# A change to a kernel

A Trainium2 kernel in Tile. Each change is traced through the code before it is run; then its result is given, and at the end why.

## The inputs

From the reference program:

~~~python
D_MODEL = 1024
BATCH = 1
SEQ = 1024
DEPTH = 1
CHUNK = 64
Q_BLOCK = 128
MIX_WIDTH = D_MODEL
GLA_WIDTH = MIX_WIDTH // 2
DSA_WIDTH = MIX_WIDTH - GLA_WIDTH
GLA_HEADS = 4
GLA_DV = GLA_WIDTH // GLA_HEADS
GLA_DK = GLA_DV // 2
GLA_QK = GLA_HEADS * GLA_DK
GLA_LOWRANK = 16
GLA_TAU = 16.0
DSA_HEADS = 8
DSA_DH = DSA_WIDTH // DSA_HEADS
IDX_HEADS = 8
IDX_DIM = 64
TOPK_MAX = 256
D_FF = 2816
LN_EPS = 1e-5
RMS_EPS = 1e-6
DEEPNORM_ALPHA = (2.0 * DEPTH) ** 0.25
DEEPNORM_BETA = (8.0 * DEPTH) ** -0.25
IN_SPLITS = (GLA_QK, GLA_QK, GLA_WIDTH, GLA_WIDTH, GLA_LOWRANK,
             DSA_WIDTH, DSA_WIDTH, DSA_WIDTH, IDX_HEADS * IDX_DIM, IDX_DIM, IDX_HEADS)
IN_TOTAL = 2 * GLA_QK + 2 * GLA_WIDTH + GLA_LOWRANK + 3 * DSA_WIDTH + IDX_HEADS * IDX_DIM + IDX_DIM + IDX_HEADS
kernel_name = "hymba_gla_dsa_macaron_deepnorm"
_drawn_inputs = setup_inputs
def setup_inputs(seed: int = 0) -> dict:
    key = jax.random.key(seed)
    ks = jax.random.split(key, 17)
    nrm = lambda k, shape, fan_in, gain=1.0: jax.random.normal(k, shape, jnp.float32) * (gain * fan_in ** -0.5)
    return {
        "x": jax.random.normal(ks[0], (BATCH, SEQ, D_MODEL), jnp.float32),
        "w_in": nrm(ks[1], (DEPTH, D_MODEL, IN_TOTAL), D_MODEL),
        "w_gla_a2": nrm(ks[2], (DEPTH, GLA_LOWRANK, GLA_QK), GLA_LOWRANK),
        "b_gla_a": 0.1 * jax.random.normal(ks[3], (DEPTH, GLA_QK), jnp.float32),
        "gla_norm_g": 1.0 + 0.02 * jax.random.normal(ks[4], (DEPTH, GLA_DV), jnp.float32),
        "w_out": nrm(ks[5], (DEPTH, MIX_WIDTH, D_MODEL), MIX_WIDTH, DEEPNORM_BETA),
        "ffn1_w_gu": nrm(ks[6], (DEPTH, D_MODEL, 2 * D_FF), D_MODEL),
        "ffn1_w_down": nrm(ks[7], (DEPTH, D_FF, D_MODEL), D_FF, DEEPNORM_BETA),
        "ffn2_w_gu": nrm(ks[8], (DEPTH, D_MODEL, 2 * D_FF), D_MODEL),
        "ffn2_w_down": nrm(ks[9], (DEPTH, D_FF, D_MODEL), D_FF, DEEPNORM_BETA),
        "ln1_g": 1.0 + 0.02 * jax.random.normal(ks[10], (DEPTH, D_MODEL), jnp.float32),
        "ln1_b": 0.02 * jax.random.normal(ks[11], (DEPTH, D_MODEL), jnp.float32),
        "ln2_g": 1.0 + 0.02 * jax.random.normal(ks[12], (DEPTH, D_MODEL), jnp.float32),
        "ln2_b": 0.02 * jax.random.normal(ks[13], (DEPTH, D_MODEL), jnp.float32),
        "ln3_g": 1.0 + 0.02 * jax.random.normal(ks[14], (DEPTH, D_MODEL), jnp.float32),
        "ln3_b": 0.02 * jax.random.normal(ks[15], (DEPTH, D_MODEL), jnp.float32),
    }
def setup_inputs(seed=0):
    import zlib
    import numpy as np
    out = dict(_drawn_inputs(seed))
    spreads = {}
    factors = {'b_gla_a': 6.666,
     'gla_norm_g': 24.136,
     'ln2_g': 2.863,
     'ln2_b': 2.716,
     'ln3_g': 8.246,
     'ln3_b': 8.229}
    for name, (base, spread) in spreads.items():
        noise = np.random.default_rng([zlib.crc32(name.encode()), seed]).standard_normal(out[name].shape)
        drawn = base * np.exp(spread * noise) if base else spread * noise
        out[name] = __import__('jax').numpy.asarray(drawn.astype(out[name].dtype))
    for name, factor in factors.items():
        out[name] = (out[name] * factor).astype(out[name].dtype)
    return out
~~~

## The kernel

This version passes the check below. Parts that the changes do not touch are left out, as marked.

~~~python
from contextlib import ExitStack, contextmanager
import concourse.bass as bass
import concourse.tile as tile
from concourse import mybir
from concourse.masks import make_identity
F32 = mybir.dt.float32
F32R = mybir.dt.float32r
BF16 = mybir.dt.bfloat16
F16 = mybir.dt.float16
I32 = mybir.dt.int32
U8 = mybir.dt.uint8
AF = mybir.ActivationFunctionType
ALU = mybir.AluOpType
PSUM = bass.MemoryType.PSUM
DRAM = bass.MemoryType.DRAM
P = 128
T = 1024
D = 1024
KD = D // P
FF = 2816
NF = FF // P
NB = T // P
HT = T // 2
HP = P // 2
TOPK = 256
ALPHA = 2.0**0.25
LN_EPS = 1e-5
RMS_EPS = 1e-6
NEG = -3.0e38
DROP = -(2.0**100)
RING = 6
# ... lines 32 to 37 stand in the diff
        self.pool = pool
        self.descs = []
        self.made = []
        self.spare = ()
        self.more = None
        self.turn = 0
    def add(self, view, loads, clear=False):
        self.descs.append((view, loads, clear))
        return len(self.descs) - 1
    def need(self, first, last, ring=RING):
        top = min(first + ring - 1, len(self.descs) - 1)
        assert last <= top
        while len(self.made) <= top:
            self._make(len(self.made))
    def _make(self, i):
        nc = self.nc
        view, loads, clear = self.descs[i]
        raw = self.raw(f"raw{i}")
        hi, lo = self.pair(i)
        if clear:
            nc.gpsimd.memset(raw, 0.0)
        for dst, src in loads:
            nc.sync.dma_start(dst(view(raw)), src)
        nc.scalar.activation(hi, raw, AF.Copy)
        if i in self.spare:
            for c in range(0, 1024, 256):
                nc.gpsimd.tensor_sub(lo[:, c : c + 256], raw[:, c : c + 256], hi[:, c : c + 256])
        else:
            nc.vector.tensor_sub(lo, raw, hi)
        self.made.append((view(hi), view(lo)))
    def get(self, i):
        return self.made[i]
    def raw(self, name):
        self.turn += 1
        pool = self.more if self.more and self.turn % 2 else self.pool
        return pool.tile([P, 1024], F32, tag="raw", name=name, bufs=2)
    def pair(self, name):
        return [
            self.pool.tile([P, 1024], F32R, tag=t, name=f"{t}{name}", bufs=RING) for t in ("whi", "wlo")
        ]
    def split(self, dst, src):
        hi, lo = dst
        self.nc.scalar.activation(hi, src, AF.Copy)
        self.nc.vector.tensor_sub(lo, src, hi)
def v_cols(t):
    return t.rearrange("p (k f) -> p k f", k=KD)
def v_rows(t):
    return t.rearrange("p (k f) -> p k f", k=2)
def v_flat(t):
    return t
def whole(v):
    return v
class Block:
    def __init__(self, ctx, tc, aps):
        self.ctx = ctx
        self.tc = tc
        self.nc = tc.nc
        self.a = aps
        nc = self.nc
        E = ctx.enter_context
        self.const = E(tc.tile_pool(name="const", bufs=1))
        self.small = E(tc.tile_pool(name="small", bufs=3))
        self.dram = E(tc.tile_pool(name="dram", bufs=1, space=DRAM))
        self.wpool = E(tc.tile_pool(name="wpool", bufs=1))
        edge = E(tc.tile_pool(name="edge", bufs=1, side="right"))
        edge.tile([P, 96], U8, name="edge")
        self.ps_pj = E(tc.tile_pool(name="ps_pj", bufs=2, space=PSUM))
        self.ps_tp = E(tc.tile_pool(name="ps_tp", bufs=2, space=PSUM))
        self.ident = self.const.tile([P, P], F32, name="ident")
        make_identity(nc, self.ident)
        self.neghalf = self.const.tile([P, 4], F32, name="neghalf")
        nc.gpsimd.memset(self.neghalf, -0.5)
# ... lines 110 to 116 left out
        self.turn = 0
# ... lines 118 to 120 left out
    def in_order(self, *engines):
        body = self.nc.cur_bb.bb.instructions
        last = body[-1]
        yield
        body = self.nc.cur_bb.bb.instructions
        start = next(k for k in reversed(range(len(body))) if body[k] is last) + 1
        prev = {}
        for i in body[start:]:
            if i.engine in (engines or (mybir.EngineType.PE,)) and i.name not in self.loose:
                if i.engine in prev:
                    self.tc.add_manual_dep(
                        i,
                        prev[i.engine].name,
                        mybir.DependencyInfo(mybir.DependencyClass.NoSync, mybir.DependencyReason.DATA),
                        reason="in_order",
                    )
                prev[i.engine] = i
    @contextmanager
    def any_order(self):
        last = self.nc.cur_bb.bb.instructions[-1]
        yield
        body = self.nc.cur_bb.bb.instructions
        start = next(k for k in reversed(range(len(body))) if body[k] is last) + 1
        self.loose.update(i.name for i in body[start:])
    @contextmanager
    def behind(self, first, engine):
        last = self.nc.cur_bb.bb.instructions[-1]
        yield
        body = self.nc.cur_bb.bb.instructions
        start = next(k for k in reversed(range(len(body))) if body[k] is last) + 1
        i = next(i for i in body[start:] if i.engine == engine)
        assert first.engine == engine
        self.tc.add_manual_dep(
            i,
            first.name,
            mybir.DependencyInfo(mybir.DependencyClass.NoSync, mybir.DependencyReason.DATA),
            reason="behind",
        )
# ... lines 159 to 168 left out
    def split_T(self, src, b, xT, k0=0, k1=KD, bank=None):
# ... lines 170 to 172 left out
        for g in range(k0, k1, 4):
            pool, tag, n = bank or (self.ps_tp, "tp", 2)
            pt = pool.tile([P, 4, P], F32, tag=tag, name=self.uid("tp"), bufs=n)
            for j in range(4):
                nc.tensor.transpose(pt[:, j, :], src[:, (g + j) * P : (g + j + 1) * P], self.ident)
# ... lines 178 to 187 left out
    def rsqrt(self, dst, src, n):
        self.nc.gpsimd.tensor_tensor(dst, src, self.neghalf[:, :n], ALU.pow)
    def bcast_row(self, pool, src, name):
        t = pool.tile([P, D], F32, tag=name, name=self.uid(name), bufs=1)
        self.tc.keep_in_program_order(self.nc.sync.dma_start(t, src.to_broadcast([P, D])))
# ... lines 193 to 202 left out
    def layer_norm(self, t, g_bc, b_bc, st, scale=1.0):
# ... lines 204 to 211 left out
        for c in range(2):
            cs = slice(c * 512, (c + 1) * 512)
            nc.vector.scalar_tensor_tensor(t[:, cs], t[:, cs], rs, b_bc[:, cs], ALU.mult, ALU.add)
    DOWN = (("A11", "11"), ("A12", "21"), ("S2", "T2"), ("S4", "22"), ("S1", "T1"), ("S3", "T3"), ("A22", "T4"))
    def two_sums(self, hl, first, second):
        for i, name in enumerate((first, second)):
            self.sums[name] = [t[:, 4 * i : 4 * i + 4, :] for t in hl]
    def turn_in(self, src, j, name):
        pt = self.ps_tp.tile([P, 4, P], F32, tag="tp", name=self.uid("tp"))
        for k in range(4):
            self.nc.tensor.transpose(pt[:, k, :], src[:, k * P : (k + 1) * P], self.ident)
        g, b = self.affine
        for k in range(4):
            r = 4 * (int(name[0]) - 1) + k
            self.nc.scalar.activation(
                src[:, k * P : (k + 1) * P], pt[:, k, :], AF.Identity, bias=b[:, r : r + 1], scale=g[:, r : r + 1]
            )
        self.split_turned(src, j, name)
    def split_turned(self, src, j, name):
        dst = [t[:, :, j * P : (j + 1) * P] for t in self.sums[name]]
        self.w.split(dst, src.rearrange("p (k t) -> p k t", k=4))
    def split_in(self, src, j, name):
        self.w.split([t[:, j, :] for t in self.sums[name]], src)
# ... lines 235 to 251 left out
    def plain_weights(self, r, between=None):
        out = {}
        for k, t in enumerate(r, 1):
            hl = [q.rearrange("p (k f) -> p k f", k=4) for q in self.w.pair(self.uid("q"))]
            if between:
                for j in range(4):
                    self.w.split([q[:, j, :] for q in hl], t[:, j, :])
                    between(4 * k - 4 + j)
            else:
                self.w.split(hl, t)
# ... lines 262 to 264 left out
    def quad_weights(self, r, out):
        G = self.nc.gpsimd
        a11, a21, a12, a22 = [t[:, :, f * P : (f + 1) * P] for t in r for f in range(2)]
        for srcs in ((("A11", a11), ("A12", a12)), (("A22", a22),)):
            hl = [t.rearrange("p (s k f) -> p s k f", s=2, k=4) for t in self.w.pair(self.uid("q"))]
            for i, (name, src) in enumerate(srcs):
                out[name] = [t[:, i] for t in hl]
                self.w.split(out[name], src)
# ... lines 273 to 277 left out
        for names, t in ((("S4", "S1"), r[1]), (("S2", "S3"), r[0])):
# ... lines 279 to 281 left out
            self.w.split(hl, t)
# ... lines 283 to 295 left out
    def bank(self, ps):
        pool, tag, n = ((ps, "y", 2), (ps, "z", 2), (self.ps_pj, "pj", 2))[self.turn % 3]
        self.turn += 1
# ... lines 299 to 332 left out
    def gate_up(self, w_gu, first, fills, ps, cp, h_dram, w_down, t_dram):
# ... lines 334 to 338 left out
            self.fill = list(items)
        def quad(g, i):
            a = {}
            w = self.quad_weights(self.quad_raw(w_gu, i * FF + 2 * g * P), a)
            next(w)
            return self.quad(a, w, ps, cp)
        def store(g, h, spare):
            a11, a12, a21, a22 = h
            s1, s2, s4 = spare
            V.tensor_add(s1, a12, a22)
            V.tensor_sub(s2, s1, a11)
            V.tensor_sub(a12, a11, a12)
            V.tensor_sub(s4, a21, s2)
            left = {"A11": a11, "A12": a21, "A22": a22, "S1": s1, "S2": s2, "S3": a12, "S4": s4}
            for m, (name, _) in enumerate(self.DOWN):
                nc.sync.dma_start(h_dram[g][m], left[name])
            for i in range(g - 2 if g < 6 else g - 1, g if g > 4 else g - 1):
                if i >= 0:
                    self.down_sums(w_down, t_dram, i)
        fill(fills[0])
        h = {}
        for c in "12":
            for i, a in enumerate(first):
                banks = [self.bank(ps) for _ in range(2)]
                for k in "12":
                    for j in range(4):
                        for f in range(2):
                            ends = [(k, j) == ("1", 0), (k, j) == ("2", 3)]
                            self.step_of(banks[f], a[f"A{f + 1}{k}"], k + c, j, *ends)
                for f in range(2):
                    if i == 0:
                        t = h[f, c] = self.c_tile(cp, "c")
                        nc.scalar.activation(t, banks[f], AF.Silu)
                    else:
                        V.tensor_mul(h[f, c], h[f, c], banks[f])
        fill(fills[1])
        begun = quad(1, 0)
        next(begun)
        assert not self.fill
        yield
        store(0, [h[f, c] for f in range(2) for c in "12"], [self.c_tile(cp, "s") for _ in range(3)])
        for g in range(1, NF // 2):
            prods = []
            for i in range(2):
                prods.append(list(begun or quad(g, i))[-1])
                begun = None
                if i == 0:
                    for t in prods[0]:
                        nc.scalar.activation(t, t, AF.Silu)
            for t, q in zip(*prods):
                V.tensor_mul(t, t, q)
            store(g, prods[0], prods[1][:3])
        self.down_sums(w_down, t_dram, NF // 2 - 1)
    def down_sums(self, w_down, t_dram, i):
        nc = self.nc
        G = nc.gpsimd
        r = []
        for j in range(2):
            t = self.w.raw(self.uid("rt"))
            f = 2 * i + j
            nc.sync.dma_start(t, w_down[f * P : (f + 1) * P, :])
            r.append(t)
        (b11, b12), (b21, b22) = [(t[:, :512], t[:, 512:]) for t in r]
        G.tensor_sub(b11, b12, b11)
        G.tensor_sub(b12, b22, b12)
        G.tensor_sub(b22, b22, b11)
        G.tensor_sub(b21, b21, b22)
        for j in range(2):
            nc.sync.dma_start(t_dram[i][j], r[j])
    def down(self, w_down, h_dram, t_dram, ps, load, after_block, after_all=None, ordered=None, room=None):
        nc = self.nc
        V = nc.vector
# ... lines 411 to 417 stand in the diff
            if name[0] == "T":
                j, c = {"T1": (0, 0), "T3": (0, 1), "T4": (1, 0), "T2": (1, 1)}[name]
                right = t_dram[i][j]
            else:
                j, c = [int(k) - 1 for k in name]
                f = 2 * i + j
                right = w_down[f * P : (f + 1) * P, :]
            if pool:
                hl = [pool.tile([P, 1024], F32R, tag=k, name=self.uid(k), bufs=more) for k in ("dhi", "dlo")]
                t = hl[1].bitcast(F32)
            else:
                t = self.w.raw(self.uid("rd"))
            nc.sync.dma_start(t[:, :HT], h_dram[i][m])
            nc.sync.dma_start(t[:, HT:], right[:, c * 512 : (c + 1) * 512])
# ... lines 432 to 437 stand in the diff
                made.append(prepare(*divmod(len(made), ng)))
# ... lines 439 to 447 stand in the diff
            lh, ll = [x[:, r * P : (r + 1) * P] for x in hl]
            wh, wl = [x[:, HT:][:, cols] for x in hl]
            bank = bank[:, cols]
            for n, (left, right) in enumerate(((lh, wh), (lh, wl), (ll, wh))):
                nc.tensor.matmul(bank, left, right, start=(i == 0 and n == 0), stop=(i == ng - 1 and n == 2))
        def res(c, y):
            V.scalar_tensor_tensor(c, c, 2.0 * ALPHA, y, ALU.mult, ALU.add)
        def inc(c, y):
            V.tensor_add(c, c, y)
        def stat(b, c):
            V.bn_stats(stats[b][:, c, :], acc[b][:, c * 512 : (c + 1) * 512])
        def finish(name, r, p):
            a1, a2 = [acc[r][:, c * 512 : (c + 1) * 512] for c in range(2)]
            b1, b2 = [acc[4 + r][:, c * 512 : (c + 1) * 512] for c in range(2)]
            if name == "A11":
                nc.scalar.activation(u[r], p, AF.Copy)
            elif name == "A12":
                res(a1, p)
            elif name == "S2":
                inc(u[r], p)
            elif name == "S4":
                res(a2, p)
            elif name == "S1":
                inc(a2, p)
                res(b2, p)
            elif name == "S3":
                inc(b2, p)
                res(b1, p)
            elif name == "A22":
                if room and r == 3:
                    for h, c in enumerate(halves):
                        if h:
                            p = self.ps_pj.tile([P, 512], F32, tag="pj", name=self.uid("pd"), bufs=2)
                        add_all(p, c)
                        inc(b1[:, c], p[:, c])
                        V.bn_stats(quarters[:, h, :], b1[:, c])
                    after_block(4 + r, acc, quarters)
                    return
                inc(b1, p)
                rest.append(lambda: (stat(4 + r, 0), after_block(4 + r, acc, stats[4 + r])))
                if not ordered:
                    rest.pop()()
        def follow(name, r):
            a1, a2 = [acc[r][:, c * 512 : (c + 1) * 512] for c in range(2)]
            b1, b2 = [acc[4 + r][:, c * 512 : (c + 1) * 512] for c in range(2)]
            if name == "A12":
                inc(a1, u[r])
                stat(r, 0)
            elif name == "S4":
                inc(a2, u[r])
            elif name == "S1":
                inc(b2, u[r])
                stat(r, 1)
                after_block(r, acc, stats[r])
            elif name == "S3":
                inc(b1, u[r])
                if room and r == 3:
                    for h, c in enumerate(halves):
                        V.bn_stats(quarters[:, 2 + h, :], b2[:, c])
                else:
                    stat(4 + r, 1)
        tail = more or 3
        halves = [slice(c, c + 256) for c in (0, 256)]
        quarters = self.small.tile([P, 4, 6], F32, tag="st4", name=self.uid("st4"), bufs=1) if room else None
        turns = [(b, k) for b in range(4) for k in (0, 4)] if after_all else []
        stats = [self.stats[:, b] for b in range(NB)]
        rest = []
        acc = None
        for m, (name, _) in enumerate(self.DOWN):
            pools = ((self.ps_tp, "tp"), (self.ps_pj, "pj")) if m % 2 else ((ps, "z"), (ps, "y"))
            out = [pool.tile([P, 512], F32, tag=t, name=self.uid("pd"), bufs=2) for pool, t in pools for _ in range(2)]
            ends = range(ng - (tail if m == last else 2), ng)
            pinned = ExitStack()
            if m == last and ordered:
                ordered.enter_context(self.in_order())
                pinned.enter_context(self.in_order(mybir.EngineType.Activation, mybir.EngineType.DVE))
            def add_all(bank, cols):
                for i in range(ng):
                    add(bank, 3, last, i, cols)
            if m == last and room:
                pinned.enter_context(self.in_order())
            for turn, grp in enumerate((range(0, 2), *([i] for i in range(2, ends[0])), ends)):
                upto(m * ng + grp[-1] + 3)
                if m in (3, 4) and turn % 2 == 0:
                    ahead()
                if grp is ends:
                    while turns and m == last:
                        after_all(*turns.pop(0), acc)
                    if not room:
                        pinned.close()
                for r in range(4):
                    for i in grp:
                        if not (room and m == last and r == 3):
                            add(out[r], r, m, i)
                    if grp is ends:
                        finish(name, r, out[r])
                if m == last and turns:
# ... lines 545 to 551 stand in the diff
                follow(name, r)
        return rest, acc
    def mixer_units(self, w_in, w_out):
        add = self.w.add
        def cols(c0):
            return w_in[:, c0 : c0 + P].rearrange("(k p) f -> p k f", p=P)
        u = {}
        u["m"] = add(
            v_cols,
            [
                (lambda v: v[:, :, 0 : C_END - C_IK], w_in[:, C_IK:C_END].rearrange("(k p) f -> p k f", p=P)),
                (lambda v: v[:, :, R_GA : R_GA + 16], w_in[:, C_GA : C_GA + 16].rearrange("(k p) f -> p k f", p=P)),
            ],
            clear=True,
        )
        u["iq"] = [add(v_cols, [(whole, cols(C_IQ + t * P))]) for t in range(4)]
        def gla_units(p):
            u["gq", p] = add(v_cols, [(whole, cols(C_GQ + p * P))])
            u["gk", p] = add(v_cols, [(whole, cols(C_GK + p * P))])
            grp = []
            for j in range(4):
                rows = w_in[j * 256 : (j + 1) * 256, :]
                grp.append(
                    add(
                        v_rows,
                        [
                            (
                                lambda v, o=o: v[:, :, o : o + 256],
                                rows[:, c + p * 256 : c + p * 256 + 256].rearrange("(k p) f -> p k f", p=P),
                            )
                            for o, c in ((0, C_GV), (256, C_GG))
                        ],
                    )
                )
            u["gvg", p] = grp[0]
        u["dk"] = [add(v_cols, [(whole, cols(C_DK + t * P))]) for t in range(4)]
        gla_units(0)
        grp = []
        for j in range(4):
            rows = w_in[j * 256 : (j + 1) * 256, C_DV : C_DV + 512]
            grp.append(add(v_rows, [(whole, rows.rearrange("(k p) f -> p k f", p=P))]))
        u["dv"] = grp[0]
        gla_units(1)
        u["dq"] = [add(v_cols, [(whole, cols(C_DQ + t * P))]) for t in range(4)]
        u["out"] = []
        for c in range(2):
            first = None
            for j in range(4):
                i = add(
                    v_rows,
                    [
                        (
                            whole,
                            w_out[j * 256 : (j + 1) * 256, c * 512 : (c + 1) * 512].rearrange(
                                "(k p) f -> p k f", p=P
                            ),
                        )
                    ],
                )
                first = i if first is None else first
            u["out"].append(first)
        return u
    def proj_feat(self, u, i, xT, m=P):
        return list(self.proj_steps(u, i, xT, m))[-1]
    def proj_steps(self, u, i, xT, m=P):
        nc = self.nc
        xh, xl = xT[0][i], xT[1][i]
        wh, wl = self.w.get(u)
        pt = self.unit_bank("pf")
        for k in range(KD):
            nc.tensor.matmul(pt[:m], wh[:, k, :m], xh[:, k, :], start=(k == 0), stop=False)
            nc.tensor.matmul(pt[:m], wh[:, k, :m], xl[:, k, :], start=False, stop=False)
# ... lines 624 to 630 left out
    def tok_steps(self, u, b, xT):
# ... lines 632 to 635 left out
        for k in range(KD):
            wh, wl = self.w.get(u + k // 2)
# ... lines 638 to 641 left out
    def index_parts(self, u, xT, ip, mT, between, later):
# ... lines 643 to 647 left out
        for i in range(2):
# ... lines 649 to 658 left out
            next(between, None)
            for t in range(4):
# ... lines 661 to 667 left out
                next(between, None)
# ... lines 669 to 683 left out
    def index_scores(self, b, parts, wI, ip, sp, ps, scores):
# ... lines 685 to 687 left out
        sc = scores[b] = sp.tile([P, n], F32, name=f"score{b}")
# ... lines 689 to 707 left out
    def search_keys(self, scores, keep, sp, tp):
        nc = self.nc
        V = nc.vector
        turn = sp.tile([P, 32], I32, name="turn")
        for i in range(31):
            nc.gpsimd.memset(turn[:, i : i + 1], (1 << i) | (1 << i >> 1))
        nc.gpsimd.memset(turn[:, 31:32], 1 << 30)
        V.tensor_scalar(turn[:, 31:32], turn[:, 31:32], -1, None, ALU.bitwise_xor)
        state = []
        for gi, grp in enumerate(((2, 3, 4, 5), (6,), (7,))):
            s = {"blocks": grp, "act": gi >= 1, "id": gi, "n": (grp[-1] + 1) * P}
            t = keep.tile([P, 3, len(grp)], I32, name=f"search{gi}")
            s.update((k, t[:, j, :]) for j, k in enumerate(("ge", "thr", "cnt")))
            state.append(s)
        def count(s, value):
            count = s["cnt"].bitcast(F32)
            for j, b in enumerate(s["blocks"]):
# ... lines 725 to 730 left out
                else:
                    junk = sp.tile([P, s["n"]], U8, tag=f"junk{s['id']}", name=self.uid("junk"), bufs=1)
# ... lines 733 to 739 left out
        for s in state:
            count(s, -1.0)
            V.tensor_scalar(s["thr"], s["ge"], turn[:, 31:32], None, ALU.bitwise_xor)
        for p in range(30, -1, -1):
            for s in state:
                count(s, float(1 << p))
                xor = (ALU.bitwise_xor, ALU.bitwise_xor)
                if len(s["blocks"]) == 1:
                    V.tensor_scalar(s["thr"], s["thr"], turn[:, p : p + 1], s["ge"], *xor)
                else:
                    V.scalar_tensor_tensor(s["thr"], s["thr"], turn[:, p : p + 1], s["ge"], *xor)
# ... lines 751 to 811 left out
    def gla_pair(self, p, g, gp, go, sgp, ps, masks, consts, o_dram):
# ... lines 813 to 885 left out
        for i in range(2):
# ... lines 887 to 893 left out
            for step, L in enumerate((0, 64, 32, 16, 8, 4, 2, 1)):
# ... lines 895 to 901 left out
                if L == 0:
# ... lines 903 to 914 left out
                    self.begun.append(nc.cur_bb.bb.instructions[-1])
# ... lines 916 to 1001 left out
    def attend(self, kst, vt, bias, q_dram, qp, ep, tp, rp, steps, begin, turn, end):
# ... lines 1003 to 1072 left out
        def spread(b, dsa):
            rc = rp.tile([P, 16], F32, tag="rc", name=self.uid("rc"), bufs=2)[:, :8]
            V.reciprocal(rc, sums.pop(b))
            self.settled = nc.cur_bb.bb.instructions[-1]
            pool, tag, n = (ps, "sp", 1) if b < 3 else (self.ps_tp, "tp", 2)
# ... lines 1078 to 1094 left out
        pools = ExitStack()
# ... lines 1096 to 1098 left out
        with self.in_order():
            for x, n in enumerate((3, 3, 2)):
                logits(x)
                for _ in range(n):
                    next(steps)
            self.unit = unit
            for _ in range(2):
                next(steps)
            for p in range(4 * NB):
# ... lines 1108 to 1114 left out
                n = STEPS.get(p, 0)
                for j in range(2):
                    turned(2 * p + j)
                    if j and p in TURNS:
                        turn(TURNS[p], cats[TURNS[p]], (ps, "sp", 1))
# ... lines 1120 to 1123 left out
                    for _ in range((n + j) // 2):
                        next(steps)
                settle(p)
        pools.close()
        assert next(steps, None) is None
    def run(self):
# ... lines 1130 to 1133 left out
        self.w.spare = range(um["gvg", 0], um["out"][0] + 4)
        x1_dram = self.dram.tile([T, D], F32, name="x1_dram")
        og_dram = self.dram.tile([T, 512], F32, name="og_dram")
        q_dram, k_dram = [
            [[self.dram.tile([512, HT], F32, name=f"{t}_{s}{i}") for s in ("hi", "lo")] for i in range(2)]
            for t in ("q", "k")
        ]
        dv_dram = [self.dram.tile([HT, 512], F32, name=f"dv_dram{i}") for i in range(2)]
        with tc.tile_pool(name="masks", bufs=1, reuse_waits="tile") as mkp:
            masks = self.gla_masks(mkp)
        h_dram = [
            [self.dram.tile([7, P, HT], F32, name=f"h{n}_dram{g}") for g in range(NF // 2)] for n in range(2)
        ]
        t_dram = [
            [self.dram.tile([2, P, D], F32, name=f"t{n}_dram{g}") for g in range(NF // 2)] for n in range(2)
        ]
        x2_dram = self.dram.tile([T, D], F32, name="x2_dram")
        firsts, seconds = range(NB // 2), range(NB // 2, NB)
        def front(n, first, t, held, left, ps, early, fed):
            V, G = nc.vector, nc.gpsimd
            def turned(j, name):
                src = {"T1": (j, 0), "T3": (j + 4, 0), "T2": (j + 4, 1), "T4": (j, 1)}
                src.update({"21": (j, 1), "12": (j + 4, 0), "22": (j + 4, 1)})
                def item():
                    if name == "T3":
                        V.tensor_sub(t(j, 0), t(j + 4, 0), t(j, 0))
                        G.tensor_sub(t(j + 4, 0), t(j + 4, 1), t(j + 4, 0))
                        V.tensor_sub(t(j + 4, 1), t(j + 4, 1), t(j, 0))
                        G.tensor_sub(t(j, 1), t(j, 1), t(j + 4, 1))
                    if (j, name) == (0, "T1"):
                        held.pop().close()
                        pool = left.enter_context(tc.tile_pool(name=f"t1_{n}", bufs=1, reuse_waits="tile"))
                        self.sums["T1"] = [pool.tile([P, 4, HT], F32R, name=f"t1{p}_{n}") for p in ("h", "l")]
                    if n == 1:
                        self.split_in(t(*src[name]), j, name)
                    elif name[0] == "T":
                        self.split_turned(t(*src[name]), j, name)
                    else:
                        self.turn_in(t(*src[name]), j, name)
                    if (j, name) == (3, "T4"):
                        held.pop().close()
                        cp.append((left.enter_context(tc.tile_pool(name=f"prod{n}", bufs=1, reuse_waits="tile")), 8))
                return item
            def spread(at, gap, items):
                return [(at + int(gap * i), turned(*item)) for i, item in enumerate(items)]
            cp = [(left.enter_context(tc.tile_pool(name=f"early{n}", bufs=1, reuse_waits="tile")), 6)]
            self.made_c = 0
            self.sums["T4"] = self.sums["12"]
            plain = [(j, name) for j in range(4) if j + 4 not in fed for name in ("12", "22")]
            pairs = [[(j, name) for name in ("T3", "T2")] for j in range(4)]
            soon = [item for j in range(len(fed)) for item in pairs[j]]
            later = [item for j in range(len(fed), 4) for item in pairs[j]] + [(j, "T1") for j in range(4)]
            rest = soon + plain
            fills = (
                spread(2, 2, early) + spread(32 - int(2.75 * len(rest)), 2.75, rest) + spread(34, 27 / len(later), later),
                spread(2, 2, [(j, "T4") for j in range(4)]),
            )
            work = self.gate_up(
                a[f"ffn{n}_w_gu"][0], first, fills, ps, cp, h_dram[n - 1], a[f"ffn{n}_w_down"][0], t_dram[n - 1]
            )
            next(work)
            return work
        def back(n, ps, src, norm, after_block, *more):
            kept, st = ExitStack(), ExitStack()
            pools = {
                t: x.enter_context(tc.tile_pool(name=f"{t}{n}", bufs=1, side="right", reuse_waits="tile"))
                for x, t in ((kept, "ln"), (kept, "acc_b"), (st, "acc_a"), (st, "u"))
            }
            ln = []
            def load():
                acc = [pools["acc_a" if b < 4 else "acc_b"].tile([P, D], F32, name=f"acc{n}_{b}") for b in range(NB)]
# ... lines 1205 to 1214 stand in the diff
                            yield
                        if not ln:
                            ln.extend(self.bcast_row(pools["ln"], a[f"{norm}_{t}"], f"{t}_bc") for t in ("g", "b"))
                return acc, [pools["u"].tile([P, HT], F32, name=f"u{n}_{r}") for r in range(4)], pieces()
            room = st.enter_context(tc.tile_pool(name="late_pairs", bufs=1, reuse_waits="tile")) if n == 2 else None
            rest = self.down(
                a[f"ffn{n}_w_down"][0], h_dram[n - 1], t_dram[n - 1], ps, load, lambda b, acc, st: after_block(b, acc, ln, st), *more, room=room
            )
            st.close()
            return rest, kept
        def two_pools(name):
            held, tiles = [], {}
            for which, bs in (("first", firsts), ("second", seconds)):
                held.append(ExitStack())
                pool = held[-1].enter_context(tc.tile_pool(name=f"{name}_{which}", bufs=1, side="right", reuse_waits="tile"))
                tiles.update((b, pool.tile([P, D], F32, name=f"{name}{b}")) for b in bs)
            return held, tiles
        def half_pair(pool, name):
            return [pool.tile([P, KD, HT], F32R, name=f"{name}{p}") for p in ("h", "l")]
        def more_raw(n):
            st = ExitStack()
            st.callback(lambda: setattr(self.w, "more", None))
            self.w.more = st.enter_context(tc.tile_pool(name=f"raw{n}", bufs=1, side="right", reuse_waits="tile"))
            return st
        self.sums = {}
        ff_stack = ExitStack()
        raw_stack = more_raw(1)
        ps_ff = ff_stack.enter_context(tc.tile_pool(name="ps_ff1", bufs=1, space=PSUM, reuse_waits="tile"))
        with ExitStack() as st:
            xp = st.enter_context(tc.tile_pool(name="sums1", bufs=1, reuse_waits="tile"))
            for names in (("11", "21"), ("22", "12"), ("T2", "T3")):
                self.two_sums(half_pair(xp, f"b{names[0]}_"), *names)
            held, xin = two_pools("xin")
            w_gu = a["ffn1_w_gu"][0]
            def t(b, half):
                return xin[b][:, half * 512 : half * 512 + 512]
            def load(c, j, half):
                k = 4 * half + j
                nc.sync.dma_start(t(4 * c + j, half), a["xT"][k * P : (k + 1) * P, c * 512 : (c + 1) * 512])
            raw = [self.quad_raw(w_gu, 0, (0, 1), lambda f: load(0, f % 4, f // 4)), self.quad_raw(w_gu, FF)]
            for half in range(2):
                for j in range(4):
                    load(1, j, half)
            with self.in_order():
                warm = self.ps_tp.tile([P, P], F32, tag="tp", name="warm")
                for _ in range(6):
                    nc.tensor.matmul(warm, self.ident, self.ident, start=True, stop=True)
                self.split_in(t(0, 0), 0, "11")
                first = [self.plain_weights(raw[0], lambda j: j < 3 and self.split_in(t(j + 1, 0), j + 1, "11"))]
                first.append(self.plain_weights(raw[1]))
                work = front(1, first, t, held, st, ps_ff, [(j, "21") for j in range(4)], ())
            for _ in work:
                pass
        xp_stack = ExitStack()
        self.xpool = xp_stack.enter_context(tc.tile_pool(name="xpool", bufs=1, reuse_waits="tile"))
        x1T = self.new_xT()
        def norm1(b, acc, ln, st):
            self.layer_norm(acc[b], *ln, st, scale=0.5)
            nc.sync.dma_start(x1_dram[b * P : (b + 1) * P, :], acc[b])
        ordered = ExitStack()
        rest, kept = back(1, ps_ff, x[0], "ln1", norm1, lambda b, k, acc: self.split_T(acc[b], b, x1T, k, k + 4), ordered)
        ff_stack.close()
        cat_stack = ExitStack()
        with ExitStack() as s2:
            bp = s2.enter_context(tc.tile_pool(name="bias", bufs=1, reuse_waits="tile"))
            sp = bp
            bias = {b: bp.tile([P, (b + 1) * P], BF16, name=f"bias{b}") for b in range(TOPK // P)}
            one = bp.tile([P, 64], F16, name="one")[:, :1]
            nc.gpsimd.memset(one, 1.0)
            for b in range(TOPK // P):
                nc.gpsimd.memset(bias[b], 0.0)
                nc.gpsimd.memset(bias[b][0:64, b * P + 64 : (b + 1) * P], DROP)
            with ExitStack() as s3:
                mp = s3.enter_context(tc.tile_pool(name="mix", bufs=1, reuse_waits="tile"))
                ps = [
                    s3.enter_context(tc.tile_pool(name=f"ps_mix{i}", bufs=2, space=PSUM, reuse_waits="tile"))
# ... lines 1291 to 1301 left out
                s4 = ExitStack()
                ip = [s4.enter_context(tc.tile_pool(name="idx0", bufs=1, reuse_waits="tile"))]
                rest, acc = rest
                def turned():
                    for b in range(4, NB):
                        rest[b - 4]()
                        if b > 4:
                            self.split_T(acc[b - 1], b - 1, x1T)
                        yield
                    self.split_T(acc[b], b, x1T)
                scores, later = {}, []
                parts = self.index_parts(um, x1T, ip, mT, turned(), later)
                next(parts)
# ... lines 1315 to 1318 left out
                def early(parts):
                    self.index_weights(mT, wI, 0)
                    for b in range(TOPK // P, 4):
                        yield from self.index_scores(b, parts, wI, ip[2], sp, ps, scores)
                later.append(early)
                parts = next(parts)
# ... lines 1325 to 1340 left out
                with s4:
                    self.index_weights(mT, wI, 1)
                    side = dk_items()
                    for b in range(4, NB):
                        for _ in range(2):
                            next(side)
                        for _ in self.index_scores(b, parts, wI, ip[2], sp, ps, scores):
# ... lines 1348 to 1419 left out
                next(side)
                items = gla_items(1)
                for _ in range(4):
                    next(items)
# ... lines 1424 to 1428 left out
                with self.in_order():
                    for _ in range(20):
                        next(fill)
                    for n in (3, 5, 5, 6, 6, 6, 6, 9, 4, 0, 0, 0) + (6,) * 6 + (3, 3, 0, 0, 0, 0):
                        next(side)
                        for _ in range(n):
                            next(fill)
# ... lines 1436 to 1438 left out
                for b in scores:
                    big = lambda: tp.tile([P, T], F32, tag="work", name=self.uid("keep"), bufs=1)
                    with self.behind(self.begun[b - 7], mybir.EngineType.DVE) if b in (5, 6) else ExitStack():
# ... lines 1442 to 1444 left out
            q0, vp, e0, e1, tp, e2, q1, rp = [
                s2.enter_context(tc.tile_pool(name=n, bufs=1, reuse_waits="tile"))
# ... lines 1447 to 1458 left out
            def load_keys(b0, b1):
                i, c0, c1 = b0 // 4, b0 % 4 * P, (b1 - 1) % 4 * P + P
                for e in range(2):
                    for j in range(2):
                        r0 = 64 * (e ^ j)
                        src = k_dram[i][j][:, c0:c1].rearrange("(q e d) t -> e d q t", e=2, d=64)
                        nc.sync.dma_start(kst[e][r0 : r0 + 64, :, b0 * P : b1 * P].bitcast(F32), src[e])
            def load_values(b0, b1):
                i = b0 // 4
                rows = dv_dram[i][b0 % 4 * P : (b1 - 1) % 4 * P + P, :]
                nc.sync.dma_start(vt[i][:, b0 % 4 : (b1 - 1) % 4 + 1, :], rows.rearrange("(b t) f -> t b f", t=P))
            loads = ExitStack()
            loads.enter_context(self.in_order(mybir.EngineType.SP))
# ... lines 1472 to 1475 left out
            cat, c0, late = [], [], []
# ... lines 1477 to 1486 left out
            def turn(b, c, bank):
# ... lines 1488 to 1492 left out
            def end(b, c):
                if b in (2, 3):
                    e = (mybir.EngineType.SP, mybir.EngineType.Activation)[b - 2]
                    late.append(next(i for i in reversed(nc.cur_bb.bb.instructions) if i.engine == e))
# ... lines 1497 to 1511 left out
            self.attend(kst, vt, bias, q_dram, qp, ep, tp, rp, steps(), begin, turn, end)
            loads.close()
        with ExitStack() as st, ExitStack() as ff_stack:
            xp = st.enter_context(tc.tile_pool(name="sums2", bufs=1, reuse_waits="tile"))
            ln_stack = ExitStack()
# ... lines 1517 to 1524 left out
            for i in range(u + 4, u + 6):
                with self.behind(late[0], late[0].engine), self.behind(late[1], late[1].engine):
                    self.w.need(i, i, 1)
            for b in range(4, NB):
                self.split_T(cat[b], b, catT, k1=4)
                with self.behind(self.settled, mybir.EngineType.DVE):
# ... lines 1531 to 1540 left out
            held, acc = two_pools("x2_")
            for b in range(NB):
                nc.sync.dma_start(acc[b], x1_dram[b * P : (b + 1) * P, :])
# ... lines 1544 to 1546 left out
            first = [self.plain_weights(raw[0])]
            self.two_sums(half_pair(xp, "b2_"), "11", "21")
            self.turn = 0
            ps_ff = ff_stack.enter_context(tc.tile_pool(name="ps_ff2", bufs=1, space=PSUM, reuse_waits="tile"))
            ordered = ExitStack()
            ordered.enter_context(self.in_order())
            for b in range(NB):
                pt = self.proj_tok(u, b, catT)
                nc.vector.scalar_tensor_tensor(acc[b][:, 512:], acc[b][:, 512:], ALPHA, pt, ALU.mult, ALU.add)
                nc.vector.bn_stats(self.stats[:, b, 1, :], acc[b][:, 512:])
                self.normalize(acc[b], self.stats[:, b])
                nc.sync.dma_start(x2_dram[b * P : (b + 1) * P, :], acc[b])
                if b == 3:
                    self.two_sums(self.new_half(1), "22", "12")
                if b >= 2:
                    self.feed(b - 2, acc[b - 2])
            ln_stack.close()
            self.two_sums(self.new_half(0), "T2", "T3")
            first.append(self.plain_weights(raw[1]))
            work = front(2, first, lambda b, half: acc[b][:, half * 512 : half * 512 + 512], held, st, ps_ff, (), (4, 5))
# ... lines 1567 to 1571 left out
            def norm2(b, acc, ln, st):
                self.layer_norm(acc[b], *ln, st, scale=0.5)
                for c in range(2):
                    cs = slice(c * 512, (c + 1) * 512)
                    nc.sync.dma_start(out[0, b * P : (b + 1) * P, cs], acc[b][:, cs])
            back(2, ps_ff, x2_dram, "ln3", norm2)[1].close()
            raw_stack.close()
    def interleave(self, main, side, n, rest=True):
        for _ in main:
            for _ in range(n):
                next(side, None)
# ... lines 1583 to 1603 left out
def emit(tc, aps):
    with ExitStack() as ctx:
# ... lines 1606 to 1625 left out
~~~

## The check

Each version is built for the chip and then run in the instruction-level simulator with its race detector on. The run must end, and the outputs must be finite and agree with the reference within bounds. A version can fail by a data race, a semaphore race, a deadlock, NaN or inf, wrong values, a read of memory that it has not written, or a refusal by the build. The simulator fills memory that was never written with NaN and refuses most reads of bytes that still belong to an earlier tile. Tile gives a tile its slot at its first write; tiles of one tag take their slots in the order in which the code first writes them, while other ready work may be reordered; a deadlock over slots is found when the kernel is built.

## Change 1, to the kernel above

~~~diff
--- before.py
+++ after.py
@@ -32,6 +32,7 @@
 C_GQ, C_GK, C_GV, C_GG, C_GA = 0, 256, 512, 1024, 1536
 C_DQ, C_DK, C_DV, C_IQ, C_IK, C_END = 1552, 2064, 2576, 3088, 3600, 3672
 R_IW, R_GA = 64, 96
+PIECES = {0: (4, 5, 6, 7), 1: (1, 5, 9), 2: (1, 5, 9), 3: (1, 5, 9), 4: (1, 5, 9)}
 class Weights:
     def __init__(self, tc, pool):
         self.nc = tc.nc
@@ -411,7 +412,7 @@
         ng = NF // 2
         last = len(self.DOWN) - 1
         made = []
-        late = {}
+        late, split = {}, []
         more = ng - 3 if room else 0
         def prepare(m, i, pool=None):
             name = self.DOWN[m][1]
@@ -432,6 +433,7 @@
             if not pool:
                 hl = self.w.pair(self.uid("d"))
             self.w.split(hl, t)
+            split[:] = nc.cur_bb.bb.instructions[-2:]
             return hl
         def upto(n):
             while len(made) < min(n, len(self.DOWN) * ng - more):
@@ -439,9 +441,9 @@
         def ahead():
             i = ng - more + len(late)
             if i < ng:
-                sp = mybir.EngineType.SP
+                sp, act, dve = mybir.EngineType.SP, mybir.EngineType.Activation, mybir.EngineType.DVE
                 first = next(k for k in reversed(nc.cur_bb.bb.instructions) if k.engine == sp)
-                with self.in_order(sp), self.behind(first, sp):
+                with self.in_order(sp), self.behind(first, sp), self.behind(split[0], act), self.behind(split[1], dve):
                     late[i] = prepare(last, i, room)
         def add(bank, r, m, i, cols=slice(0, HT)):
             hl = late[i] if m == last and i in late else made[m * ng + i]
@@ -545,7 +547,7 @@
                     after_all(*turns.pop(0), acc)
                 if acc is None:
                     acc, u, pieces = load()
-                elif m < 4 and grp is not ends and (turn % 2 if m else turn > 3):
+                elif grp is not ends and (m < 4 and (turn % 2 if m else turn > 3) if not room else turn in PIECES.get(m, ())):
                     next(pieces)
             pinned.close()
             for r in range(4):
@@ -1205,10 +1207,13 @@
                 if n == 2:
                     rows = [self.bcast_row(pools["u"], a[f"ln2_{t}"], f"x2_{t}") for t in ("g", "b")]
                 def pieces():
+                    sp = mybir.EngineType.SP
                     for b0, c in ((0, 0), (0, 1), (4, 1), (4, 0)):
                         cs = slice(c * 512, (c + 1) * 512)
                         for b in range(b0, b0 + 4):
-                            nc.sync.dma_start(acc[b][:, cs], src[b * P : (b + 1) * P, cs])
+                            first = next(k for k in reversed(nc.cur_bb.bb.instructions) if k.engine == sp)
+                            with self.behind(first, sp) if n == 2 and (b0 or c) else ExitStack():
+                                nc.sync.dma_start(acc[b][:, cs], src[b * P : (b + 1) * P, cs])
                             if n == 2:
                                 nc.gpsimd.tensor_mul(acc[b][:, cs], acc[b][:, cs], rows[0][:, cs])
                                 nc.gpsimd.tensor_add(acc[b][:, cs], acc[b][:, cs], rows[1][:, cs])
~~~

### Trace

1. The diff, hunk by hunk.
 - (a) A table `PIECES` is added, keyed by `m` and holding turn numbers.
 - (b) `late, split = {}, []` adds a list to `down`.
 - (c) `prepare` ends with `split[:] = nc.cur_bb.bb.instructions[-2:]`.
 - (d) `ahead` wraps `prepare(last, i, room)` in two more `behind` contexts, on Activation and DVE. Tags `dhi` and `dlo` are unchanged.
 - (e) The condition on `next(pieces)` now uses `turn in PIECES.get(m, ())` when `room` is set; otherwise the old rule stands.
 - (f) `pieces()` puts an SP edge around each load of `acc[b][:, cs]` when `n == 2 and (b0 or c)`.

2. Hunks (b) and (c). `self.w.split(hl, t)` emits `nc.scalar.activation(hi, src, AF.Copy)` and then `nc.vector.tensor_sub(lo, src, hi)`. The last two entries of the body are therefore one Activation and one DVE instruction, and `split` holds them in that order. Is it filled before `ahead` reads it? `upto(m * ng + grp[-1] + 3)` runs at m=0, turn 0, well before m=3. Filled in time.

3. Hunk (d). `behind(first, engine)` takes the first instruction of that engine in its body and asserts `first.engine == engine`. `split[0]` is Activation and is paired with `act`; `split[1]` is DVE and is paired with `dve`. The arguments are evaluated on entry, so the inner `prepare` overwriting `split` does not alter them. The body of a late `prepare` has two DMAs, one activation and one subtraction, so `next(...)` finds an instruction for each engine. The new edges run from a later instruction to an earlier one on the same queue. Can they close a cycle? The earlier split belongs to a ring pair already prepared, and its own waits point back to matmuls emitted before it. Those matmuls do not depend on the late pair, which is used only at m=6. No cycle appears in the printed lines.

4. How often is `ahead` called? With `m in (3, 4) and turn % 2 == 0` the turns are 0, 2, 4, 6 and 8, so there are ten calls for `more = ng - 3 = 8` pairs; `if i < ng` drops the surplus. All eight late pairs exist before m=6.

5. Hunk (f). `first` is the latest SP instruction when the piece is emitted, and the DMA in the `with` body is on `nc.sync`, so the lookup succeeds. The `yield` stands after the `with`, so no other instruction enters its body. The edge follows program order. `b0 or c` leaves out only group (0, 0). No fault in the edge itself.

6. Hunk (e), the trip count of turns. `FF = 2816`, `NF = 22`, `ng = 11`. For m other than `last`, `ends = range(ng - 2, ng)` = 9, 10. The enumeration is `range(0, 2)` as turn 0, then `[2]` to `[8]` as turns 1 to 7, then `ends` as turn 8. There are nine turns, 0 to 8, and turn 8 is excluded by `grp is not ends`. Usable turns are 0 to 7.

7. What did the old rule give? At m=0, `turn > 3` gives 4, 5, 6, 7, four calls; the `load()` happens on the first trip with `acc is None`, turn 0. At m=1, 2, 3, `turn % 2` gives 1, 3, 5, 7, four calls each. Total 16.

8. How many does `pieces()` need? It loops over four groups `((0, 0), (0, 1), (4, 1), (4, 0))` with four blocks each, and the `yield` is at the indentation of the block loop's body, so there is one load per resume. The `if not ln` line follows each group of four and costs no resume of its own. Sixteen resumes are needed.

9. What does the new rule give with `room`, which is set only for n=2? m=0: turns 4, 5, 6, 7, four calls. m=1: `(1, 5, 9)` matches turns 1 and 5; turn 9 does not exist by step 6. That is two calls. The same holds for m=2, 3 and 4. Total 4 + 2·4 = 12. Is there any other caller of `pieces`? In the printed lines, `next(pieces)` stands only there, all of `down`'s loop is printed, and the returned value is `rest, acc`, so nobody outside drains it.

10. Which loads land, and when?
 - Resumes 0–3 at m=0 load `acc[0..3][:, :512]`.
 - Resumes 4, 5 (m=1) and 6, 7 (m=2) load `acc[0..3][:, 512:]`.
 - Resumes 8, 9 (m=3) and 10, 11 (m=4) load `acc[4..7][:, 512:]`.
 - Group (4, 0), that is `acc[4..7][:, 0:512]`, is never started.

11. Who reads these? `DOWN` is A11, A12, S2, S4, S1, S3, A22 for m=0 to 6.
 - A12 at m=1: `res(a1, p)` reads `acc[r][:, :512]`, loaded at m=0.
 - S4 at m=3: `res(a2, p)` reads `acc[r][:, 512:]`, complete at m=2.
 - S1 at m=4: `res(b2, p)` reads `acc[4 + r][:, 512:]`; the last two arrive at turns 1 and 5, and `finish` runs at turn 8. In time.
 - S3 at m=5: `res(b1, p)` is `V.scalar_tensor_tensor(c, c, 2.0 * ALPHA, y, ALU.mult, ALU.add)` with `c` = `acc[4 + r][:, 0:512]`. It reads its own output as input.

12. Does anything else write those columns before S3? `finish` touches b1 only at S3 and A22, and `follow` only at S3, after `res`. These `acc` tiles are fresh tiles of pool `acc_b2`; their source `x2_dram` was written earlier, but the copy is not emitted. The tile takes its slot at the write of its right half, so the left half holds whatever was there: bytes of an earlier tile on that side, or never-written NaN. The first `finish("S3", 0, ...)` reads 512 columns of `acc[4]` that its tile has not written.

13. For n=1, `room` is None, the old branch applies, and 16 pieces are loaded. The first FFN is unaffected, so the failure first appears in the second `down`.

14. Weighing. The edges in hunks (c), (d) and (f) hold up on the printed lines. The turn number 9 in `PIECES` lies beyond the last turn, 8, so four of the sixteen residual loads are lost on every schedule, and the vector engine reads the left halves of `acc[4]` to `acc[7]` unwritten. The simulator should refuse that read. The forecast is a read of memory not written by its tile.

Verdict before the run: it reads memory that it has not written, or goes out of bounds (chance of passing: 3 in 100).

### Result

The version read memory that it had not written, or went out of bounds.

~~~text
RuntimeError: Attempt to read data for sbuf tensor acc2_4_15302 (id: 1931) accessed memory that's potentially conflicting with
  - t1l_2_12227 (line 1168, 
~~~

## Trying a fix

Steps 9 to 12 found it: turn 9 never occurs. The message names acc2_4 (id 1931), that is `acc[4]`; line 1168 belongs to t1l_2, an earlier tile, and the text is cut there. A repair must supply four more resumes before S3; turn 7 does so.

~~~diff
--- before.py
+++ after.py
@@ -33,5 +33,5 @@
 C_DQ, C_DK, C_DV, C_IQ, C_IK, C_END = 1552, 2064, 2576, 3088, 3600, 3672
 R_IW, R_GA = 64, 96
-PIECES = {0: (4, 5, 6, 7), 1: (1, 5, 9), 2: (1, 5, 9), 3: (1, 5, 9), 4: (1, 5, 9)}
+PIECES = {0: (4, 5, 6, 7), 1: (1, 5, 7), 2: (1, 5, 7), 3: (1, 5, 7), 4: (1, 5, 7)}
 class Weights:
     def __init__(self, tc, pool):
~~~

The table now gives 4 + 4·3 = 16 resumes. Group (0, 1) is complete at m=2, turn 1, group (4, 1) at m=3, turn 5, and group (4, 0) at m=4, turn 7, each before its reader S4, S1 or S3. No tile is added. The risk is that the restored loads, chained on SP beside the late pairs, meet an ordering fault that the missing ones hid; all edges follow program order, so it weighs little. Chance of passing: 88 in 100.

The patched version passed the check.

The run confirms that sixteen resumes are enough: the read is no longer refused and the values agree. The patch cures the fault and gives up nothing of the change: the loads still reach into `m` = 4, and the new edges stay. Any third turn from 2 to 7 other than 5 gives the same count. The edges of hunks (d) and (f) passed together, and neither was tried without the other; the patched version was not run on a chip.

## Why change 1 failed

The rule that decides stands in the check: most reads of bytes that still belong to an earlier tile are refused. The printed part of the message does not show the reading instruction; by the code, `res` at "S3" is the first to read columns of `acc[4]` that nothing has written. The old condition protected these lines: it gave 4 + 3·4 = 16 resumes, all before `m` = 4. By the code a chip would be harmed: stale bytes would stand in for the residual in the left half of blocks 4 to 7, and the layer norm of those blocks, whose statistics cover both halves, would spread the error over their whole rows (not run).

The trace in hindsight. Steps 6 to 9 decided it, and recounted they hold, as do step 10's list of loads and step 11's order of readers. Step 12 has one false phrase: "bytes of an earlier tile on that side". The message names `t1l_2`, whose pool `t1_{n}` is opened without `side="right"`, while `acc_b2` is opened with it. The result closes step 12's choice between old bytes and never-written NaN: old bytes. Step 3's doubt about a cycle through the new edges is answered by the patched version, which keeps those edges and builds.

To carry over. When a table of turn numbers replaces a rule that resumes a generator of loads, count the turns the loop really has, less the excluded one, and check that the resumes still equal the generator's yields and that each load comes before its own first reader.
